# Four-layer transformer stack with attention, gated pooling and convolution branches

A Trainium2 kernel in raw Bass, and a series of changes to it. Each change is traced through the code, then its result is given.

The kernel carries the activations `x` through two differing layers, built by a Python `for l in range(2)`, and then through two trips of a device loop opened by `Counts.repeat`. The sync queue loads weights in units of 2048 columns into `raw`; the units are split into a high part `wH` and a remainder `wL`, and the matmul queue fills one of two halves of the PSUM tensor `G` for each job. The scalar and vector queues read those halves, and gpsimd computes reciprocal square roots, low-order remainders, the pooling sums and the `merge` adds. Order comes from hand-written semaphores: `job_done` and `job_free` pass the halves of `G` back and forth, and others such as `mg_ready` guard the halves of `sq`. Each queue but sync keeps its own `Counts`, whose `Pos` counters give the semaphore values to wait for and the parity that selects a buffer.

## The inputs

The reference program's inputs, by name, type and shape:

~~~text
x: float32 [1, 512, 1024]
mem: float32 [1, 256, 1024]
mix_norm_g: float32 [2, 1024]
ev_w_in: float32 [1, 1024, 4096]
ev_ret_norm_g: float32 [1, 4, 128]
ev_hg_norm_g: float32 [1, 4, 128]
hg_lb_logits: float32 [3, 512]
ev_w_out: float32 [1, 1024, 1024]
od_w_in: float32 [1, 1024, 3072]
od_q_norm_g: float32 [1, 128]
od_k_norm_g: float32 [1, 128]
rel_bias: float32 [32, 8]
od_w_out: float32 [1, 1024, 1024]
xa_norm_g: float32 [2, 1024]
xa_mem_norm_g: float32 [2, 1024]
xa_w_q: float32 [2, 1024, 1024]
xa_w_kv: float32 [2, 1024, 2048]
xa_q_norm_g: float32 [2, 256]
xa_k_norm_g: float32 [2, 256]
xa_w_o: float32 [2, 1024, 1024]
ffn_norm_g: float32 [2, 1024]
ffn_w_in: float32 [2, 1024, 5632]
ffn_conv_w: float32 [2, 3, 2816]
ffn_conv_b: float32 [2, 2816]
ffn_w_out: float32 [2, 2816, 1024]
norm_mix_g_2: float32 [2, 1024]
w_in_2: float32 [2, 1024, 5640]
forget_b_2: float32 [2, 8]
q_norm_g_2: float32 [2, 64]
k_norm_g_2: float32 [2, 64]
w_attn_out_2: float32 [2, 512, 1024]
conv_w_2: float32 [2, 3, 256]
w_conv_out_2: float32 [2, 256, 1024]
pool_w_2: float32 [2, 4, 64, 256]
pool_scale_2: float32 [2, 1024]
w_o_2: float32 [2, 1024, 1024]
norm_ffn_g_2: float32 [2, 1024]
w_ffn_in_2: float32 [2, 1024, 5632]
w_ffn_out_2: float32 [2, 2816, 1024]
~~~

## The kernel

This version passes the check below. Parts that the changes do not touch are left out, as marked.

~~~python
import contextlib
import math
import numpy as np
import concourse.bass as bass
from concourse import mybir
F32 = mybir.dt.float32
F32R = mybir.dt.float32r
I32 = mybir.dt.int32
ALU = mybir.AluOpType
ACT = mybir.ActivationFunctionType
AX = mybir.AxisListType
P = 128
S = 512
M = 256
D = 1024
KT = D // P
ST = S // P
FT = 22
EPS = 1e-6
F_FLOOR = 1e-6
MASKED = -1e30
UNIT = 2048
# ... lines 23 to 27 left out
PX = {}
for _name, _n in (("ret", 4), ("hg", 4), ("lb", 12), ("oq", 1), ("ok", 1)):
    PX[_name] = (sum(n for _, n in PX.values()), _n)
PX_N = sum(n for _, n in PX.values())
# ... lines 32 to 37 left out
N_UNITS = sum(UNITS_1) + 2 * UNITS_2
JOBS_1 = (70, 66)
JOBS_2 = 70
HG_LEVELS = (32, 16, 8, 4)
HG_CHUNK = 64
E_W = 640
CHAIN_2, CHAIN_P = 103, 12
def tables():
# ... lines 46 to 70 left out
        ratio = (np.log(np.maximum(d, 1).astype(np.float32) / np.float32(16)).astype(np.float32)
                 / np.float32(math.log(2048 / 16))).astype(np.float32)
        large = np.minimum(16 + (ratio * np.float32(16)).astype(np.int32), 31)
        bucket = np.where(d < 16, d, large)
        onehot[bucket[ok], b, np.nonzero(ok)[0]] = 1.0
        onehot[32, b, ~ok] = 1.0
    f = lambda a: np.ascontiguousarray(a.reshape(a.shape[0], -1), np.float32)
    reset = np.tile((np.arange(S) % HG_CHUNK != 0).astype(np.float64), (P, 1))
    decay = np.concatenate([decay.reshape(P, -1), reset], 1)
    return {"rotary": f(rot), "decay": f(decay), "hg_masks": f(masks), "causal": f(causal),
            "pool_inv": f(pool), "onehot": f(onehot)}
class Pos:
    def __init__(self):
        self.base, self.off = 0, 0
    @property
    def v(self):
        return self.base + self.off
    @property
    def p(self):
        return self.off % 2
def wait(eng, sem, v):
    if not isinstance(v, int) or v > 0:
        eng.wait_ge(sem, v)
class Counts:
    NAMES = ("job", "unit", "sq", "stat", "bc", "row", "nrm", "hd", "piece", "lay", "ar",
             "mg", "mh", "chain")
    def __init__(self, eng, chain_sem=None):
        self.eng, self.sem = eng, chain_sem
        for n in self.NAMES:
            setattr(self, n, Pos())
    def link(self, ins):
        ins.then_inc(self.sem, 1)
        self.chain.off += 1
        self.eng.wait_ge(self.sem, self.chain.v)
    @contextlib.contextmanager
    def repeat(self, n, **per):
        before = {k: (getattr(self, k).base, getattr(self, k).off) for k in self.NAMES}
        with self.eng.Fori(0, n) as i:
            for k in self.NAMES:
                if per.get(k, 0):
                    pos = getattr(self, k)
                    pos.base = pos.base + i * per[k]
            yield i
        for k, (base, off) in before.items():
            pos = getattr(self, k)
            grew = pos.off - off
            assert grew in (0, per.get(k, 0)), (k, grew, per.get(k, 0))
            pos.base, pos.off = base, off + n * grew
def program(nc, a, out, scratch):
    ctx = contextlib.ExitStack()
    with ctx:
        WS_T = 44
        base = (nc.sbuf_base + 31) // 32 * 32
        ws = ctx.enter_context(nc.sbuf_tensor("ws", [P, WS_T, S], F32))
        assert nc.sbuf_base - base == WS_T * S * 4
        wsr = nc.alloc_sbuf_tensor_at("wsr", [P, WS_T, S], F32R, offset=base)
        def sb(name, shape, dt=F32):
            return ctx.enter_context(nc.sbuf_tensor(name, shape, dt))
        def sem(name):
            return ctx.enter_context(nc.semaphore(name))
        x = sb("x", [P, KT, S])
        hH = sb("hH", [P, KT, S], F32R)
        hL = sb("hL", [P, KT, S], F32R)
        raw = sb("raw", [P, 2, UNIT])
        wH = sb("wH", [P, 2, UNIT], F32R)
        wL = sb("wL", [P, 2, UNIT], F32R)
        sq = sb("sq", [P, 2, 2, S])
        tn = sb("tn", [P, 2, S])
        diag = sb("diag", [P, 2, S])
# ... lines 140 to 160 left out
        G = ctx.enter_context(nc.psum_tensor("G", [P, 4, S], F32))
        psS = ctx.enter_context(nc.psum_tensor("psS", [P, 2, S], F32))
        psT = ctx.enter_context(nc.psum_tensor("psT", [P, 2, S], F32))
        st = psS[:, 0, 0:64]
        QR, KR, V0, RG, SD, GQ, KEY, CUM, GI, GG, DEC, RST = 0, 4, 8, 12, 16, 19, 23, 27, 31, 35, 39, 43
        ROT = 16
        OS, XC, OS2 = QR, KR, KEY
        ZA, ZB, DD, SX2, SX1 = 0, 4, 8, 12, 39
        MEMT, MH, ML, KX, MV, XQ, XP, XPT = 0, 4, 8, 12, 16, 20, 28, 31
        OQ, OK, OV, OE, OP, OPT = 0, 8, 16, 24, 32, 36
        FQ, FK, FV, FP, CDEC, FNC, FPT, CX, CB, CC, PX_, PINV, PL = 0, 4, 8, 12, 15, 16, 24, 32, 34, 36, 38, 40, 42
        MG, GATE = 8, 16
        def flat(t, n):
            return ws[:, t:t + n, :].rearrange("p a b -> p (a b)")
# ... lines 175 to 223 left out
        JOBS_ALL = sum(JOBS_1) + 2 * JOBS_2
        def col1(l, name, i, n=1):
            o = P1[name][0] + i
            return par1[:, l, o:o + n]
        def colx(name, i, n=1):
            o = PX[name][0] + i
            return parx[:, o:o + n]
        def col2(name, i, n=1):
            o = P2[name][0] + i
            return pc[:, o:o + n]
        LAYER = dict(job=JOBS_2, unit=UNITS_2, sq=12, stat=4, bc=10, row=32, nrm=16, hd=FT // 2, piece=8,
# ... lines 235 to 237 left out
        def _(sp):
            sp.dma_start(x[:], a["x"]).then_inc(x_in, 16)
            for dst, s_ in ((par1[:], a["par1"]), (parx[:], a["parx"]), (par2[:], a["par2"]), (fb[:], a["fb"]),
                            (causal[:], a["causal"]), (hmask[:], a["hg_masks"])):
                sp.dma_start(dst, s_).then_inc(par_in, 16)
            for j in range(2):
                sp.dma_start(raw[:, j, :], a["units"][j]).then_inc(raw_in[j], 16)
# ... lines 245 to 252 left out
        def _(pe):
            c = Counts(pe)
            def take_unit():
                pe.wait_ge(wl_ready, c.unit.v + 1)
            def take_job():
                pe.wait_ge(job_free, c.job.v + 1)
            def end_job(mm):
                mm.then_inc(job_done, 1)
                c.job.off += 1
            def passes(o, w0, w1, op, k, cols, first, last, swap=False):
                u = c.unit.p
                for n, (w, h) in enumerate(((wH, op[0]), (wH, op[1]), (wL, op[0]))):
# ... lines 265 to 267 left out
                return mm
            def two_tiles(op, kts, ncol=256, a0=0, w=S, first=True, last=True, operand=None):
                for i, k in enumerate(kts):
                    if operand:
# ... lines 272 to 277 left out
            def plain(op, w=S, operand=None):
                take_unit()
                take_job()
                end_job(two_tiles(op, range(KT), w=w, operand=operand))
                c.unit.off += 1
# ... lines 283 to 292 left out
            def normed(k):
                pe.wait_ge(nl_ready, c.nrm.v + k + 1)
            def stats(kind, m, ntt=ST, npairs=4):
                if m == 0:
                    wait(pe, ms_ready, c.stat.v)
                pe.wait_ge(sq_ready, c.sq.v + 1)
                for tt in range(ntt):
                    for t in range(2):
# ... lines 301 to 318 left out
            def spread(w=S, lo=0, hi=P, bank=None):
                pe.wait_ge(diag_ready, c.bc.v + 1)
                pe.matmul(psT[lo:hi, c.bc.p if bank is None else bank, 0:w], ones[:, lo:hi],
                          diag[:, c.bc.p, 0:w], start=True, stop=True).then_inc(rb_ready, 1)
                c.bc.off += 1
            def residual(op, pieces=None, mem=False, operand=None, own_spread=True):
                for jj in range(4):
                    if pieces is None:
                        plain(op, operand=operand if jj == 0 else None)
                    else:
                        take_job()
                        for n, kts in enumerate(pieces):
                            take_unit()
                            mm = two_tiles(op, kts, first=n == 0, last=n == len(pieces) - 1)
                            if n == len(pieces) - 1:
                                end_job(mm)
                            else:
                                mm.then_inc(piece_done, 1)
                                c.piece.off += 1
                            c.unit.off += 1
                    if mem and jj == 0:
                        for m in range(4):
                            stats("all", m, ntt=2)
                    if mem and jj == 1:
                        spread(w=M)
                    if jj:
                        stats("all", jj - 1)
                stats("all", 3)
                if own_spread:
                    spread()
            def attention(rows, nk, probs, score, pv, per_job):
                pe.wait_ge(kv_ready, c.lay.v + 1)
                pe.wait_ge(ms_ready, c.stat.v)
                def head(h):
                    pe.wait_ge(pt_ready, c.row.v + (h + 1) * ST)
                    if h % per_job == 0:
                        take_job()
# ... lines 356 to 358 left out
                for s_ in range(rows + 2):
                    if s_ < rows:
                        wait(pe, p_exp, c.row.v + (s_ - 1))
                        score(s_).then_inc(s_done, 1)
                    r = s_ - 2
                    if r >= 0:
                        pe.wait_ge(p_ready, c.row.v + (r + 1))
                        wait(pe, pt_ready, c.row.v + (r - 1))
                        for kt in range(nk(r)):
# ... lines 368 to 489 left out
                    def score(r):
                        h, qt = r // ST, r % ST
                        return pe.matmul(psS[:, r % 2, 0:(qt + 1) * P], ws[:, OQ + h, qt * P:qt * P + P],
                                         ws[:, OK + h, 0:(qt + 1) * P], start=True, stop=True)
                    def pv(h):
                        for kt in range(ST):
                            mm = pe.matmul(G[:, c.job.p * 2 + h % 2, kt * P:S], ov[:, kt, h * P:h * P + P],
                                           opt[:, h % 2, kt, kt * P:S], start=(kt == 0), stop=(kt == ST - 1))
                        return mm
# ... lines 499 to 517 left out
                def score(r):
                    h, qt = r // ST, r % ST
                    for t in range(2):
                        mm = pe.matmul(psS[:, r % 2, 0:M], ws[:, XQ + 2 * h + t, qt * P:qt * P + P],
                                       kx[:, 2 * h + t, :], start=(t == 0), stop=(t == 1))
                    return mm
# ... lines 524 to 604 left out
        def _(act):
# ... lines 606 to 614 left out
            def step(read=None, unit=True):
                act.wait_ge(job_done, c.job.v + 1)
                g = G[:, c.job.p * 2:c.job.p * 2 + 2, :]
                if read:
                    read(g)
                c.job.off += 1
                if unit:
                    split(job_done, c.job.v)
            def square(src, w=S):
                wait(act, sq_used, c.sq.v - 1)
                activation(sq[:, c.sq.p, :, 0:w], src, ACT.Square).then_inc(sq_ready, 1)
                c.sq.off += 1
            def store(dst, func):
                def read(g):
                    activation(dst, g, func).then_inc(act_read, 1)
                    c.ar.off += 1
                return read
            def heads(oH, w=S):
                for k in range(len(oH)):
                    act.wait_ge(tn_ready, c.nrm.v + 1)
                    activation(oH[k], tn[:, k % 2, 0:w], ACT.Copy).then_inc(nh_ready, 1)
                    c.nrm.off += 1
            h_tiles = [hH[:, k, :] for k in range(KT)]
            def residual(pieces=False, mem=None):
                if mem is not None:
                    act.dma_start(memt, a["mem"]).then_inc(mem_in, 16)
                    act.wait_ge(mem_in, 16 * (mem + 1))
                    for m in range(4):
                        square(memt[:, 2 * m:2 * m + 2, :], M)
                for jj in range(4):
                    if pieces:
                        for n in range(2):
                            act.wait_ge(piece_done, c.piece.v + 1)
                            c.piece.off += 1
                            split(piece_done, c.piece.v)
                    step()
                    act.wait_ge(job_free, c.job.v + 2)
                    square(x[:, 2 * jj:2 * jj + 2, :])
                    if mem is not None and jj == 1:
                        heads([mH[:, k, :] for k in range(KT)], M)
            def attention(rows, nk, probs, exp, copy, out_h, per_job):
                n_out = 0
                def out():
                    nonlocal n_out
                    step(store(out_h(n_out), ACT.Copy), unit=False)
                    n_out += 1
# ... lines 661 to 674 left out
            def exp_plain(r, p_):
                return activation(p_, p_, ACT.Exp, bias=mxt[:, r % 4:r % 4 + 1], accum_out=den[:, r % 4:r % 4 + 1])
            def copy_rows(pt, n):
                def copy(r):
                    h, qt = r // ST, r % ST
                    k = n(r)
                    return activation(pt[:, h % 2, 0:k, qt * P:qt * P + P],
                                      psT[:, r % 2, 0:k * P].rearrange("p (k q) -> p k q", q=P), ACT.Copy)
                return copy
# ... lines 684 to 722 left out
            act.dma_start(scratch.rearrange("h (p w) -> h p w", w=E_W + 1)[:, :, 0:E_W],
                          bs.unsqueeze(1).to_broadcast([8, P, E_W])).then_inc(bias_out, 16)
            act.wait_ge(x_in, 16)
            for m in range(4):
# ... lines 727 to 779 left out
                def exp(r):
                    return activation(xprobs(r), psS[:, r % 2, 0:M], ACT.Exp, bias=mxt[:, r % 4:r % 4 + 1],
                                      scale=rsq[:, r:r + 1], accum_out=den[:, r % 4:r % 4 + 1])
# ... lines 783 to 788 left out
            with c.repeat(2, chain=2, **LAYER):
# ... lines 790 to 792 left out
                for j in range(10):
                    step(square if j < 4 else None)
                act.wait_ge(f_done, c.lay.v - 2)
                act.wait_ge(job_free, c.job.v + 2)
                ft = lambda n: ws[0:8, FNC + n, :]
# ... lines 798 to 803 left out
                attention(32, None, probs, lambda r: exp_plain(r, probs(r)),
                          copy_rows(fpt, lambda r: r % ST + 1), lambda m: wsr[:, FQ + 2 * m:FQ + 2 * m + 2, :], 4)
                act.wait_ge(pd_ready, c.lay.v - 3)
                activation(wsr[0:64, PX_:PX_ + 2, :], sq[0:64, 0], ACT.Copy)
                activation(wsr[64:P, PX_:PX_ + 2, :], sq[64:P, 1], ACT.Copy).then_inc(pdh_ready, 1)
                for jj in range(4):
                    step(unit=jj == 3)
                def gates(second):
                    for jj in range(4):
                        def read(g):
                            if second:
                                act.wait_ge(job_free, c.job.v - 1)
                            store(ws[:, GATE + 2 * jj:GATE + 2 * jj + 2, :], ACT.Sigmoid)(g)
                        step(read)
                gates(False)
                gates(True)
                act.wait_ge(cv_ready, c.lay.v - 3)
                activation(wsr[:, CC:CC + 2, :], ws[:, CX:CX + 2, :], ACT.Copy).then_inc(cvh_ready, 1)
                for jj in range(4):
                    step(unit=jj == 3)
                gates(True)
                for jj in range(4):
                    step(unit=jj % 2 == 1)
                    act.wait_ge(mg_ready, c.mg.v + (2 + 5 + jj))
                    activation(hH[:, 2 * jj:2 * jj + 2, :], ws[:, MG + 2 * jj:MG + 2 * jj + 2, :], ACT.Copy)\
                        .then_inc(mgh_ready, 1)
# ... lines 830 to 835 left out
        def _(dve):
            c = Counts(dve, dve_chain)
            V = nc.vector
            def split():
                g = c.unit
                dve.wait_ge(wh_ready, g.v + 1)
                V.tensor_tensor(wL[:, g.p, :], raw[:, g.p, :], wH[:, g.p, :].bitcast(F32), ALU.subtract)\
                    .then_inc(wl_ready, 1)
                g.off += 1
            def step(read=None, unit=True, act_too=False):
                dve.wait_ge(job_done, c.job.v + 1)
                if act_too:
                    dve.wait_ge(act_read, c.ar.v + 1)
                    c.ar.off += 1
                g = G[:, c.job.p * 2:c.job.p * 2 + 2, :]
                if read:
                    read(g)
                else:
                    dve.wait_ge(job_free, c.job.v + 2)
                    V.memset(tick[:], 0.0).then_inc(job_free, 1)
                c.job.off += 1
                if unit:
                    split()
            def store(dst, form=lambda g: g, mul=None):
                def read(g):
                    if mul is None:
                        V.tensor_copy(dst, form(g)).then_inc(job_free, 1)
                    else:
                        V.tensor_scalar(dst, form(g), mul, None, ALU.mult).then_inc(job_free, 1)
                return read
            quarters = lambda g: g.rearrange("p a (b c) -> p (a b) c", c=256)
            def squared(m, read):
                def both(g):
                    dve.wait_ge(sq_ready, c.sq.v + (m + 1))
                    read(g)
                return both
            def rstd(pairs, cols, count):
                c.sq.off += pairs
                dve.wait_ge(sq_used, c.sq.v)
                V.tensor_scalar(ms[:, 0:cols], st[:, 0:cols], 1.0 / count, EPS, ALU.mult, ALU.add).then_inc(ms_ready, 1)
                c.stat.off += 1
                dve.wait_ge(rs_ready, c.stat.v)
            def diagonal(cols):
                wait(dve, rb_ready, c.bc.v - 1)
                for tt, col in enumerate(cols):
                    ins = V.tensor_scalar(diag[:, c.bc.p, tt * P:tt * P + P], ident[:], rsb[:, col:col + 1], None, ALU.mult)
                ins.then_inc(diag_ready, 1)
                c.bc.off += 1
            def norm(src, gain, w=S):
                dve.wait_ge(rb_ready, c.bc.v)
                bank = (c.bc.off - 1) % 2
                for k in range(KT):
                    wait(dve, nl_ready, c.nrm.v - 1)
                    V.scalar_tensor_tensor(tn[:, k % 2, 0:w], src(k), gain(k), psT[:, bank, 0:w], ALU.mult, ALU.mult)\
                        .then_inc(tn_ready, 1)
                    c.nrm.off += 1
            def norm_x(gain):
                rstd(4, ST, D)
                diagonal(range(ST))
                norm(lambda k: x[:, k, :], gain)
            def residual(pieces=False, mem=None):
                for jj in range(4):
                    if pieces:
                        split()
                        split()
                    def add(g):
                        V.tensor_tensor(x[:, 2 * jj:2 * jj + 2, :], x[:, 2 * jj:2 * jj + 2, :], g, ALU.add)\
                            .then_inc(job_free, 1)
                    step(add)
                    if mem is not None and jj == 0:
                        rstd(4, 2, D)
                        diagonal(range(2))
                    if mem is not None and jj == 1:
                        norm(lambda k: memt[:, k, :], lambda k: col1(mem, "mem", k), M)
            def attention(rows, probs, row, out_h, out_l, per_job):
                n_out = 0
                def out():
                    nonlocal n_out
                    def tail(g):
                        V.tensor_tensor(out_l(n_out), g, out_h(n_out).bitcast(F32), ALU.subtract).then_inc(job_free, 1)
                    step(tail, unit=False, act_too=True)
                    n_out += 1
                for s_ in range(rows + 2):
                    if s_ < rows:
                        dve.wait_ge(s_done, c.row.v + (s_ + 1))
                        row(s_)
                    r = s_ - 1
                    if 0 <= r < rows:
                        dve.wait_ge(p_exp, c.row.v + (r + 1))
                        c.link(V.reciprocal(rden[:, r % 4:r % 4 + 1], den[:, r % 4:r % 4 + 1]))
                        V.tensor_scalar(probs(r), probs(r), rden[:, r % 4:r % 4 + 1], None, ALU.mult).then_inc(p_ready, 1)
# ... lines 927 to 931 left out
                c.lay.off += 1
            def row_max(r, src):
                return V.tensor_reduce(mxt[:, r % 4:r % 4 + 1], src, AX.X, ALU.max, negate=True)
            def ffn(l):
                def pair_step(i):
                    dve.wait_ge(job_done, c.job.v + 1)
                    g = G[:, c.job.p * 2:c.job.p * 2 + 2, :]
                    if l is not None:
                        dve.wait_ge(act_y, c.hd.v + 1)
                        for tap, lag in ((1, 1), (0, 2)):
                            for t in range(2):
                                w = par1[:, l, bass.ds(i * 2 + (P1["cw"][0] + tap * FT + t), 1)]
                                ins = V.scalar_tensor_tensor(sq[:, 0, t, lag:S], g[:, t, 0:S - lag], w,
                                                             sq[:, 0, t, lag:S], ALU.mult, ALU.add)
                                if (tap, t) == (1, 1):
                                    c.link(ins)
                        ins.then_inc(job_free, 1)
                    else:
                        dve.wait_ge(act_g, c.hd.v + 1)
                        dve.wait_ge(job_free, c.job.v + 2)
                        V.memset(tick[:], 0.0).then_inc(job_free, 1)
                    c.job.off += 1
                    split()
                    dve.wait_ge(job_done, c.job.v + 1)
                    g = G[:, c.job.p * 2:c.job.p * 2 + 2, :]
                    dve.wait_ge(act_g, c.hd.v + 1)
                    dve.wait_ge(ffn_ready, c.hd.v + 1)
                    V.tensor_tensor(sq[:, 1], sq[:, 0], g, ALU.mult).then_inc(job_free, 1)
                    c.job.off += 1
                    c.hd.off += 1
                    split()
                per_chain = 1 if l is not None else 0
                with c.repeat(FT // 2, job=2, unit=2, hd=1, chain=per_chain) as i:
                    pair_step(i)
                residual(pieces=True)
            dve.sem_inc(job_free, 2)
            dve.sem_inc(ffn_ready, 1)
            dve.sem_inc(mg_ready, 2)
            V.memset(ws[32:33, 12, 0:8], MASKED).then_inc(b33_mask, 1)
            c.link(V.memset(halves[:], 0.0))
            V.memset(halves[0:64, 0:1], 1.0).then_inc(consts, 1)
            V.memset(halves[64:P, 1:2], 1.0).then_inc(consts, 1)
            dve.wait_ge(par_in, 96)
            m4, lb, oml = lbt[:, 12:16], lbt[:, 16:20], lbt[:, 20:24]
            c.link(V.tensor_tensor(m4, colx("lb", 0, 4), colx("lb", 4, 4), ALU.max))
            c.link(V.tensor_tensor(m4, m4, colx("lb", 8, 4), ALU.max))
            V.tensor_tensor(lbt[:, 0:12].rearrange("p (r h) -> p r h", r=3),
                            colx("lb", 0, 12).rearrange("p (r h) -> p r h", r=3),
                            m4.unsqueeze(1).to_broadcast([P, 3, 4]), ALU.subtract).then_inc(lb_sub, 1)
            V.tensor_scalar(gqk[:, 0:1], colx("oq", 0), colx("ok", 0), P ** -0.5, ALU.mult, ALU.mult)
            for l in range(2):
                for t in range(2):
                    V.tensor_scalar(gqk[:, 1 + 2 * l + t:2 + 2 * l + t], col1(l, "xq", t), col1(l, "xk", t),
                                    256 ** -0.5, ALU.mult, ALU.mult)
            dve.wait_ge(lb_exp, 1)
            c.link(V.tensor_tensor(m4, lbt[:, 0:4], lbt[:, 4:8], ALU.add))
            c.link(V.tensor_tensor(m4, m4, lbt[:, 8:12], ALU.add))
            c.link(V.reciprocal(m4, m4))
            c.link(V.tensor_tensor(lb, lbt[:, 0:4], m4, ALU.mult))
            c.link(V.tensor_scalar(oml, lb, -1.0, 1.0, ALU.mult, ALU.add))
            split()
            split()
# ... lines 994 to 1000 left out
            c.link(V.tensor_tensor(bm, bm, bb[:, 2, :], ALU.max))
            V.tensor_tensor(bb, bb, bm.unsqueeze(1).to_broadcast([8, 3, E_W]), ALU.subtract).then_inc(bias_sub, 1)
            dve.wait_ge(bias_exp, 1)
            c.link(V.tensor_tensor(bs, bb[:, 0, :], bb[:, 1, :], ALU.add))
# ... lines 1005 to 1010 left out
            for l in range(2):
                if l == 0:
                    dve.wait_ge(table_in, 32)
                    dve.wait_ge(nl_ready, c.nrm.v)
                    dve.wait_ge(bias_out, 16)
                    def rotary(dst):
                        def read(g):
                            p0, p1 = slice(0, 64), slice(64, P)
# ... lines 1019 to 1063 left out
                    for h in range(4):
                        dve.wait_ge(mean_done, h + 1)
                        V.scalar_tensor_tensor(ws[:, XC + h, :], psS[:, h % 2, :], -1.0 / P, ws[:, OS + h, :],
                                               ALU.mult, ALU.add).then_inc(xc_ready, 1)
                    def head_norm(src, gain, gate):
                        rstd(2, 16, P)
                        first = c.bc.off
                        diagonal(range(4))
                        for h in range(4):
                            if h < 3:
                                diagonal(range(4 * h + 4, 4 * h + 8))
                            dve.wait_ge(rb_ready, c.bc.v - (1 if h < 3 else 0))
                            o = ws[:, src + h, :]
                            c.link(V.scalar_tensor_tensor(o, o, gain(h), psT[:, (first + h) % 2, :], ALU.mult, ALU.mult))
                            wait(dve, nl_ready, c.nrm.v - 1)
                            V.tensor_tensor(tn[:, h % 2, :], o, ws[:, gate + h, :], ALU.mult).then_inc(tn_ready, 1)
                            c.nrm.off += 1
# ... lines 1081 to 1086 left out
                    def blocks(t, half):
                        v = t.rearrange("p (n two l) -> p n two l", two=2, l=half)
                        return v[:, :, 0, :], v[:, :, 1, :]
# ... lines 1090 to 1129 left out
                            mask(lev - 1)
                        dve.wait_ge(he_exp, lev + 1)
                        if lev == 0:
                            V.tensor_tensor(flat(ZA, 4), flat(ZA, 4), key, ALU.mult)
                            ins = V.tensor_tensor(flat(ZB, 4), flat(ZB, 4), gq, ALU.mult)
                        else:
                            V.tensor_tensor(z0, z0, blocks(key, half)[0], ALU.mult)
                            ins = V.tensor_tensor(z1, z1, blocks(gq, half)[1], ALU.mult)
                        ins.then_inc(hz_ready, 1)
                    mask(7)
                    for m in range(2):
                        step(store(ws[:, OS2 + 2 * m:OS2 + 2 * m + 2, :]), unit=False)
                    head_norm(OS2, lambda h: colx("hg", h), GG)
                else:
                    for j in range(12):
                        if j < 4:
                            step(squared(j, store(ws[:, OQ + 2 * j:OQ + 2 * j + 2, :], mul=gqk[:, 0:1])))
                        elif j < 8:
                            if j == 4:
                                rstd(4, 32, P)
                            step(squared(j - 4, store(ws[:, OK + 2 * (j - 4):OK + 2 * (j - 4) + 2, :])))
                        else:
                            step(store(ov[:, :, (j - 8) * 256:(j - 8) * 256 + 256], quarters))
                    rstd(4, 32, P)
                    first = c.bc.off
                    diagonal(range(4))
                    for h in range(8):
                        if h < 7:
                            diagonal(range(4 * h + 4, 4 * h + 8))
                        dve.wait_ge(rb_ready, c.bc.v - (1 if h < 7 else 0))
                        ins = V.tensor_tensor(ws[:, OK + h, :], ws[:, OK + h, :], psT[:, (first + h) % 2, :], ALU.mult)
                    ins.then_inc(kv_ready, 1)
                    dve.wait_ge(e_in, 16)
                    probs = lambda r: ws[:, OP + r % 3, 0:(r % ST + 1) * P]
                    def row(r):
                        h, qt = r // ST, r % ST
                        c.link(V.scalar_tensor_tensor(probs(r), psS[:, r % 2, 0:(qt + 1) * P], rsq[:, r:r + 1],
                                                      ws[:, OE + h, (3 - qt) * P:S], ALU.mult, ALU.add))
                        row_max(r, probs(r)).then_inc(mx_ready, 1)
                    attention(32, probs, row, lambda m: hH[:, 2 * m:2 * m + 2, :], lambda m: hL[:, 2 * m:2 * m + 2, :], 2)
                residual(mem=l)
                norm_x(lambda k: col1(l, "xa", k))
                for j in range(8):
                    if j < 4:
                        step(squared(j, store(kx[:, 2 * j:2 * j + 2, :], lambda g: g[:, :, 0:M])))
                    else:
                        step(store(xv[:, :, (j - 4) * 256:(j - 4) * 256 + 256],
                                   lambda g: g[:, 0, :].rearrange("p (b c) -> p b c", c=256)))
                rstd(4, 8, 256)
                first = c.bc.off
                diagonal((0, 1))
                for j in range(4):
                    if j < 3:
                        diagonal((2 * j + 2, 2 * j + 3))
                    def queries(g):
                        for t in range(2):
                            ins = V.tensor_scalar(ws[:, XQ + 2 * j + t, :], g[:, t, :],
                                                  gqk[:, 1 + 2 * l + t:2 + 2 * l + t], None, ALU.mult)
                        ins.then_inc(job_free, 1)
                    step(squared(j, queries))
                    dve.wait_ge(rb_ready, c.bc.v - (1 if j < 3 else 0))
                    ins = V.tensor_tensor(kx[:, 2 * j:2 * j + 2, :], kx[:, 2 * j:2 * j + 2, :],
                                          psT[:, (first + j) % 2, 0:M].unsqueeze(1).to_broadcast([P, 2, M]), ALU.mult)
                ins.then_inc(kv_ready, 1)
                rstd(4, 16, 256)
                xprobs = lambda r: ws[:, XP + r % 3, 0:M]
                def row(r):
                    c.link(row_max(r, psS[:, r % 2, 0:M]))
                    V.tensor_tensor(mxt[:, r % 4:r % 4 + 1], mxt[:, r % 4:r % 4 + 1], rsq[:, r:r + 1], ALU.mult)\
                        .then_inc(mx_ready, 1)
# ... lines 1200 to 1205 left out
            with c.repeat(2, chain=CHAIN_2, **LAYER) as l:
# ... lines 1207 to 1222 left out
                ft = lambda n: ws[0:8, FNC + n, :]
                dve.wait_ge(f_act, c.lay.v - 2)
                c.link(V.tensor_scalar(ft(3), psT[0:8, 0, :], fbc[:, 0:1], 0.0, ALU.add, ALU.min))
                c.link(V.tensor_tensor(ft(3), ft(3), ft(2), ALU.subtract))
# ... lines 1227 to 1233 left out
                for t in range(4):
                    if t < 3:
                        diagonal(k_cols(2 * t + 2))
                        diagonal(k_cols(2 * t + 3))
                    dve.wait_ge(rb_ready, c.bc.v - (2 if t < 3 else 0))
                    ins = V.tensor_tensor(ws[:, FK + t, :], ws[:, FK + t, :], psT[:, t % 2, :], ALU.mult)
                ins.then_inc(kv_ready, 1)
                probs = lambda r: ws[:, FP + r % 3, 0:(r % ST + 1) * P]
                def row(r):
                    h, qt = r // ST, r % ST
                    n = (qt + 1) * P
# ... lines 1245 to 1253 left out
                    def pools(g):
                        for t in range(2):
                            ins = V.tensor_scalar(ws[:, MG + 2 * jj + t, :], g[:, t, :], col2("ps", 2 * jj + t), None, ALU.mult)
                        ins.then_inc(job_free, 1)
                    step(pools, unit=jj == 3)
                for jj in range(4):
                    def gated(g):
                        o = ws[:, MG + 2 * jj:MG + 2 * jj + 2, :]
                        V.tensor_tensor(o, o, ws[:, GATE + 2 * jj:GATE + 2 * jj + 2, :], ALU.mult).then_inc(job_free, 1)
# ... lines 1263 to 1266 left out
                c.link(V.tensor_tensor(z, z, y, ALU.mult))
                for tap, lag in ((2, 0), (1, 1), (0, 2)):
                    for t in range(2):
                        w = col2("cw", tap * 2 + t)
                        if lag == 0:
                            ins = V.tensor_scalar(y[:, t, :], z[:, t, :], w, None, ALU.mult)
                        else:
                            ins = V.scalar_tensor_tensor(y[:, t, lag:S], z[:, t, 0:S - lag], w, y[:, t, lag:S],
                                                         ALU.mult, ALU.add)
                    c.link(ins)
                V.tensor_tensor(y, y, ws[:, CB:CB + 2, :], ALU.mult).then_inc(cv_ready, 1)
                for jj in range(4):
                    step(None, act_too=True)
                dve.wait_ge(cvh_ready, c.lay.v - 3)
                V.tensor_tensor(wsr[:, CB:CB + 2, :], y, wsr[:, CC:CC + 2, :].bitcast(F32), ALU.subtract)\
                    .then_inc(cvl_ready, 1)
                def branch(unit):
                    for jj in range(4):
                        def gated(g):
                            dve.wait_ge(mg_ready, c.mg.v + 1)
                            V.tensor_tensor(sq[:, c.mg.p], ws[:, GATE + 2 * jj:GATE + 2 * jj + 2, :], g, ALU.mult)\
                                .then_inc(job_free, 1)
                            c.mg.off += 1
                        step(gated, unit=unit(jj))
                branch(lambda jj: jj == 3)
                for jj in range(4):
                    step(None, act_too=True)
                branch(lambda jj: jj % 2 == 1)
                c.mh.off += 4
                residual()
                norm_x(lambda k: col2("ffn", k))
                ffn(None)
        @block.gpsimd
        def _(pool):
            c = Counts(pool, pool_chain)
            W = nc.gpsimd
            W.memset(ident[:], 0.0).then_inc(pool_chain, 1)
            c.chain.off += 1
            W.memset(ones[:], 1.0).then_inc(consts, 1)
            W.memset(neghalf[:], -0.5).then_inc(consts, 1)
            pool.wait_ge(pool_chain, 1)
            W.affine_select(out=ident[:], in_=ident[:], compare_op=ALU.not_equal, fill=1.0, base=0,
                            pattern=[[-1, P]], channel_multiplier=1).then_inc(consts, 1)
            pool.wait_ge(consts, 5)
            def rstd(dst, cols):
                pool.wait_ge(ms_ready, c.stat.v + 1)
                W.tensor_tensor(dst[:, 0:cols], ms[:, 0:cols], neghalf[:].to_broadcast([P, cols]), ALU.pow)\
                    .then_inc(rs_ready, 1)
                c.stat.off += 1
            def tails(oH, oL, w=S):
                for k in range(len(oH)):
                    pool.wait_ge(nh_ready, c.nrm.v + 1)
                    W.tensor_tensor(oL[k], tn[:, k % 2, 0:w], oH[k].bitcast(F32), ALU.subtract).then_inc(nl_ready, 1)
                    c.nrm.off += 1
            h_h, h_l = [hH[:, k, :] for k in range(KT)], [hL[:, k, :] for k in range(KT)]
            m_h, m_l = [mH[:, k, :] for k in range(KT)], [mL[:, k, :] for k in range(KT)]
            def norm(hs=h_h, ls=h_l, w=S):
                rstd(rsb, w // P)
                tails(hs, ls, w)
            def ffn():
                with c.repeat(FT // 2, hd=1) as i:
                    pool.wait_ge(ffn_h, c.hd.v + 1)
                    W.tensor_tensor(aL[:, bass.ds(i * 2, 2), :], sq[:, 1], aH[:, bass.ds(i * 2, 2), :].bitcast(F32),
                                    ALU.subtract).then_inc(ffn_ready, 1)
                    c.hd.off += 1
# ... lines 1332 to 1337 left out
                else:
                    rstd(rsq, 32)
                    rstd(rsb, 32)
                norm(m_h, m_l, M)
                norm()
                rstd(rsb, 8)
                rstd(rsq, 16)
                norm()
                ffn()
                if l == 0:
                    norm()
            c.job.off = sum(JOBS_1)
            c.lay.off = 3
            c.sq.off, c.bc.off, c.row.off, c.piece.off = 0, 0, 0, 0
            with c.repeat(2, chain=CHAIN_P, job=JOBS_2, stat=4, nrm=16, hd=FT // 2, lay=1, mg=8, mh=4):
                norm()
                rstd(rsq, 32)
                rstd(rsb, 32)
                pool.wait_ge(job_free, c.job.v + 12)
                pool.wait_ge(kv_ready, c.lay.v + 1)
                pool.wait_ge(pinv_in, (c.lay.v - 2) * 16)
                u, pa, pb = ws[:, PX_:PX_ + 2, :], sq[:, 0], sq[:, 1]
                for src, dst, lag in ((u, pa, 1), (pa, pb, 2), (pb[:, 1:2, :], pa[:, 1:2, :], 4),
                                      (pa[:, 1:2, :], pb[:, 1:2, :], 8)):
                    n = src.shape[1]
                    c.link(W.tensor_tensor(dst[:, :, 0:lag], src[:, :, 0:lag],
                                           ones[:, 0:lag].unsqueeze(1).to_broadcast([P, n, lag]), ALU.mult))
                    c.link(W.tensor_tensor(dst[:, :, lag:S], src[:, :, lag:S], src[:, :, 0:S - lag], ALU.add))
                inv = ws[:, PINV:PINV + 2, :]
                for d, s_ in ((pa, slice(0, 64)), (pb, slice(64, P))):
                    c.link(W.tensor_tensor(d[s_], d[s_], inv[s_], ALU.mult))
                c.link(W.tensor_tensor(pa[0:64], pa[0:64], u[0:64], ALU.subtract))
                W.tensor_tensor(pb[64:P], pb[64:P], u[64:P], ALU.subtract).then_inc(pd_ready, 1)
                pool.wait_ge(pdh_ready, c.lay.v - 2)
                c.link(W.tensor_tensor(wsr[0:64, PL:PL + 2, :], pa[0:64], wsr[0:64, PX_:PX_ + 2, :].bitcast(F32),
                                       ALU.subtract))
                W.tensor_tensor(wsr[64:P, PL:PL + 2, :], pb[64:P], wsr[64:P, PX_:PX_ + 2, :].bitcast(F32), ALU.subtract)\
                    .then_inc(pdl_ready, 1)
                c.lay.off += 1
                c.job.off += 10 + 4 + 2 + 4 + 8
                def merge(last):
                    for jj in range(4):
                        pool.wait_ge(job_free, c.job.v + 3)
                        o = ws[:, MG + 2 * jj:MG + 2 * jj + 2, :]
                        W.tensor_tensor(o, o, sq[:, c.mg.p], ALU.add).then_inc(mg_ready, 1)
                        c.mg.off += 1
                        c.job.off += 1
                        if last:
                            pool.wait_ge(mgh_ready, c.mh.v + 1)
                            W.tensor_tensor(hL[:, 2 * jj:2 * jj + 2, :], o, hH[:, 2 * jj:2 * jj + 2, :].bitcast(F32),
                                            ALU.subtract).then_inc(mgl_ready, 1)
                            c.mh.off += 1
# ... lines 1390 to 1395 left out
def _columns(v):
    return np.asarray(v, np.float32).reshape(-1, P).T
def _unit(w, k0, k1, c0, c1):
    part = w[k0 * P:k1 * P, c0:c1].reshape(k1 - k0, P, c1 - c0).transpose(1, 0, 2).reshape(P, -1)
    u = np.zeros((P, UNIT), np.float32)
    u[:, :part.shape[1]] = part
    return u
def _units(w, width=256):
    return [_unit(w, 0, w.shape[0] // P, c, c + width) for c in range(0, w.shape[1], width)]
def _out_units(w):
    return [_unit(w, k0, k1, c, c + 256) for c in range(0, D, 256) for k0, k1 in ((0, 8), (8, 16), (16, 22))]
def _in_units(w):
    half = w.shape[1] // 2
    return [u for c in range(0, half, 256) for u in (_unit(w, 0, KT, c, c + 256), _unit(w, 0, KT, half + c, half + c + 256))]
def kernel(**inputs):
# ... lines 1411 to 1450 left out
    a = {k: nc.dram_tensor("in_" + k, v.shape, F32, kind="ExternalInput").ap() for k, v in arrays.items()}
    out = nc.dram_tensor("out_x", (P, KT, S), F32, kind="ExternalOutput").ap()
    scratch = nc.dram_tensor("bias_rows", (8, P * (E_W + 1)), F32, kind="Internal").ap()
# ... lines 1454 to 1457 left out
~~~

## The check

Each version is built for the chip and then run in the instruction-level simulator with its race detector on. The run must end, and the outputs must be finite and agree with the reference within bounds. A version can fail by a data race (a PSUM bank conflict among them), a semaphore race, a deadlock, NaN or inf, wrong values, a read of memory that it has not written, or a refusal by the build. The simulator fills memory that was never written with NaN and refuses most reads of bytes that still belong to an earlier tile.

## Change 1, to the kernel above

~~~diff
--- before.py
+++ after.py
@@ -966,7 +966,6 @@
                 residual(pieces=True)
             dve.sem_inc(job_free, 2)
             dve.sem_inc(ffn_ready, 1)
-            dve.sem_inc(mg_ready, 2)
             V.memset(ws[32:33, 12, 0:8], MASKED).then_inc(b33_mask, 1)
             c.link(V.memset(halves[:], 0.0))
             V.memset(halves[0:64, 0:1], 1.0).then_inc(consts, 1)
~~~

The change removes `dve.sem_inc(mg_ready, 2)`, one of the increments the vector queue makes on its semaphores before its first work. Two things are to be checked: whether the first `dve.wait_ge(mg_ready, c.mg.v + 1)` in `gated` can be met before `merge` on gpsimd has incremented `mg_ready`, and whether the scalar queue's wait for `c.mg.v + (2 + 5 + jj)` matches the total that `mg_ready` reaches.

`mg_ready` is raised in two printed places: the removed `dve.sem_inc(mg_ready, 2)` and `.then_inc(mg_ready, 1)` on the add in `merge`. The first `gated` of `branch` has `c.mg.v` = 0, so it waits for 1 before its multiply, and that multiply carries `.then_inc(job_free, 1)`. On gpsimd its job is number 136 + 28 = 164, and `merge` waits for `c.job.v + 3` = 167. The two seeds of `job_free` and 164 earlier jobs give 166. The missing one comes only from the multiply, which waits for `merge`: the circle is closed.

The other queues then run dry. `take_job` lets jobs 164 and 165 start and wants 167 for job 166; the scalar queue's `step` waits for that job's `job_done`.

The scalar wait for `2 + 5 + jj` counts the seeds as well. At jj = 0 it wants 7, five merges now give 5, and `merge` with `last` stops for `mgh_ready`. That second fault belongs to the later `branch`, which the vector queue never reaches.

Verdict: it deadlocks.

Result: the version deadlocked.

~~~text
DeadlockException: Deadlock detected!
simulate(): machine quiescent with 31 timeline(s) still parked — deadlock:
  core 0 I-11639: parked on SemWait { wait: SyncWait { sync_type: semaphore, id: 104, ant_name: Some("job_done"), wait_mode: sem_ge_reg, wait_value: None, wait_reg: Some("Activation_tmp_11635") }, receive_overhead_ns: 4 }
  core 0 I-14722: parked on SemWait { wait: SyncWait { sync_type: semaphore, id: 171, ant_name: Some("mg_ready"), wait_mode: sem_ge_reg, wait_value: None, wait_reg: Some("DVE_tmp_14719") }, receive_overhead_ns: 7 }
  core 0 I-14724: parked on DeviceAcquire { device: Engine { engine: DVE, component: WAIT_STAGE }, role: OTHER, parts: DeviceParts { mask: 65535, mode: 0 } }
[cut]
~~~

## Change 2, to the kernel above

~~~diff
--- before.py
+++ after.py
@@ -1359,9 +1359,7 @@
                 u, pa, pb = ws[:, PX_:PX_ + 2, :], sq[:, 0], sq[:, 1]
                 for src, dst, lag in ((u, pa, 1), (pa, pb, 2), (pb[:, 1:2, :], pa[:, 1:2, :], 4),
                                       (pa[:, 1:2, :], pb[:, 1:2, :], 8)):
-                    n = src.shape[1]
-                    c.link(W.tensor_tensor(dst[:, :, 0:lag], src[:, :, 0:lag],
-                                           ones[:, 0:lag].unsqueeze(1).to_broadcast([P, n, lag]), ALU.mult))
+                    c.link(W.tensor_copy(dst[:, :, 0:lag], src[:, :, 0:lag]))
                     c.link(W.tensor_tensor(dst[:, :, lag:S], src[:, :, lag:S], src[:, :, 0:S - lag], ALU.add))
                 inv = ws[:, PINV:PINV + 2, :]
                 for d, s_ in ((pa, slice(0, 64)), (pb, slice(64, P))):
~~~

The change fills the first `lag` columns of each pooling step on gpsimd with `W.tensor_copy` in place of a multiply by `ones`, and drops `n`. Two things are to be checked: whether the copy writes the same values to the same region of `dst` for both the two-row and one-row sources, and whether the `c.link` calls per pass still add up to `CHAIN_P`.

`ones` is filled by `W.memset(ones[:], 1.0)`, so the old instruction wrote `src * 1.0`, which is `src`, in fp32. The copy names the same views, `dst[:, :, 0:lag]` and `src[:, :, 0:lag]`. They have shape [128, 2, lag] for lags 1 and 2 and [128, 1, lag] for lags 4 and 8. `n` served only to broadcast `ones` to that shape. Source and destination are different buffers in every pass (`u` to `pa`, `pa` to `pb`, and back). With the add on `lag:S`, every column of `dst` is still written. All operands lie in SBUF, and the Trainium skill's GPSIMD page lists `tensor_copy` among that engine's operations.

Each pass still makes two `c.link` calls, so four passes make 8. The two multiplies by `inv` add 2, the subtraction on `pa[0:64]` adds 1, and the first write of `PL` adds 1: 12, equal to `CHAIN_P`. The copy sits inside `c.link`, so gpsimd waits for its completion before the next instruction reads or writes those buffers.

Verdict: it passes the check.

Result: the version passed the check.

## Change 3, to the kernel above

~~~diff
--- before.py
+++ after.py
@@ -1151,7 +1151,6 @@
                         else:
                             step(store(ov[:, :, (j - 8) * 256:(j - 8) * 256 + 256], quarters))
                     rstd(4, 32, P)
-                    first = c.bc.off
                     diagonal(range(4))
                     for h in range(8):
                         if h < 7:
~~~

The change deletes `first = c.bc.off` ahead of the key normalisation in the second layer's self-attention on the vector queue. Two things are to be checked: whether `first` is already bound in that scope when `psT[:, (first + h) % 2, :]` is read, and whether the parity of the value it holds selects the `psT` bank that `spread` filled for each head.

The same function assigns `first = c.bc.off` again before the cross-attention's `diagonal((0, 1))`, outside the `if l == 0` and its `else`. That line runs at l = 0, while the deleted one stood in the `else` that runs at l = 1. The `first` inside `head_norm` is local to it. At the read, `first` is therefore bound to the count taken in layer 0.

Each `diagonal` call adds 1 to `c.bc.off`. After that binding, layer 0 calls `diagonal((0, 1))` and three more under `if j < 3`, which makes 4. gpsimd has two `norm()` calls after `rstd(rsq, 16)`, one before `ffn()` and one under `if l == 0`; each serves a vector normalisation with one `diagonal`, which makes 2. In layer 1 the twelve steps and both `rstd(4, 32, P)` call none. The old value is 6 short, an even number, so `(first + h) % 2` still names the bank that `spread` takes from `c.bc.p`. The `rb_ready` waits use `c.bc.v`, and the cross-attention rebinds `first`.

Verdict: it passes the check.

Result: the version passed the check.
